# A change to a kernel

A Trainium2 kernel in raw Bass. Each change is traced through the code before it is run; then its result is given, and at the end why.

## The inputs

From the reference program:

~~~python
D_MODEL = 1024
BATCH = 1
SEQ = 512
DEPTH = 2
GRID_W = 64
CTX_LEN = 256
EPS = 1e-6
ATTN_Q_BLOCK = 128
NA_HEADS = 4
NA_HEAD_DIM = 64
NA_WIN_H = 8
NA_WIN_W = 16
NA_WIDTH = NA_HEADS * NA_HEAD_DIM
MLA_HEADS = 4
MLA_Q_RANK = 256
MLA_KV_RANK = 128
MLA_NOPE_DIM = 64
MLA_ROPE_DIM = 32
MLA_V_DIM = 64
MLA_WIDTH = MLA_HEADS * MLA_V_DIM
ROPE_THETA = 10000.0
GLA_HEADS = 4
GLA_DK = 64
GLA_DV = 128
GLA_KW = GLA_HEADS * GLA_DK
GLA_VW = GLA_HEADS * GLA_DV
GLA_GATE_RANK = 16
GLA_TAU = 16.0
GLA_CHUNK = 64
N_BRANCH = 3
N_EXPERTS = 16
EXPERT_FF = 1024
EC_CAPACITY = 2
IN_SIZES = (NA_WIDTH, NA_WIDTH, NA_WIDTH,
            MLA_Q_RANK, MLA_KV_RANK, MLA_ROPE_DIM,
            GLA_KW, GLA_KW, GLA_VW, GLA_GATE_RANK, GLA_GATE_RANK, GLA_VW,
            D_MODEL, D_MODEL, D_MODEL)
D_IN = sum(IN_SIZES)
kernel_name = 'hybrid_na_mla_gla_ec_diffusion_block'
_drawn_inputs = setup_inputs
def setup_inputs(seed: int = 0) -> dict:
    key = jax.random.key(seed)
    ks = iter(jax.random.split(key, 32))
    def nrm(shape, std):
        return jax.random.normal(next(ks), shape, jnp.float32) * std
    def gain(shape):
        return 1.0 + nrm(shape, 0.02)
    D = D_MODEL
    return {
        'x': nrm((BATCH, SEQ, D), 1.0),
        'c': nrm((BATCH, D), 1.0),
        'ctx': nrm((BATCH, CTX_LEN, D), 1.0),
        'c_ctx': nrm((D,), 1.0),
        'ada_w': nrm((DEPTH, D, 6 * D), 0.5 * D ** -0.5),
        'ada_b': nrm((DEPTH, 6 * D), 0.01),
        'norm1': gain((DEPTH, D)),
        'norm2': gain((DEPTH, D)),
        'w_in': nrm((DEPTH, D, D_IN), D ** -0.5),
        'na_rpb': nrm((DEPTH, NA_HEADS, 2 * NA_WIN_H - 1, 2 * NA_WIN_W - 1), 0.1),
        'mla_q_norm': gain((DEPTH, MLA_Q_RANK)),
        'mla_w_uq': nrm((DEPTH, MLA_Q_RANK, MLA_HEADS * (MLA_NOPE_DIM + MLA_ROPE_DIM)), MLA_Q_RANK ** -0.5),
        'mla_kv_norm': gain((DEPTH, MLA_KV_RANK)),
        'mla_w_ukv': nrm((DEPTH, MLA_KV_RANK, MLA_HEADS * (MLA_NOPE_DIM + MLA_V_DIM)), MLA_KV_RANK ** -0.5),
        'gla_w_af': nrm((DEPTH, GLA_GATE_RANK, GLA_KW), GLA_GATE_RANK ** -0.5),
        'gla_b_af': 1.0 + nrm((DEPTH, GLA_KW), 0.5),
        'gla_w_ab': nrm((DEPTH, GLA_GATE_RANK, GLA_KW), GLA_GATE_RANK ** -0.5),
        'gla_b_ab': 1.0 + nrm((DEPTH, GLA_KW), 0.5),
        'gla_o_norm': gain((DEPTH, GLA_DV)),
        'w_br_a': nrm((DEPTH, NA_WIDTH, D), NA_WIDTH ** -0.5),
        'w_br_b': nrm((DEPTH, MLA_WIDTH, D), MLA_WIDTH ** -0.5),
        'w_br_c': nrm((DEPTH, GLA_VW, D), GLA_VW ** -0.5),
        'w_out': nrm((DEPTH, D, D), D ** -0.5),
        'moe_router': nrm((DEPTH, D, N_EXPERTS), D ** -0.5),
        'moe_w_gate': nrm((DEPTH, N_EXPERTS, D, EXPERT_FF), D ** -0.5),
        'moe_w_up': nrm((DEPTH, N_EXPERTS, D, EXPERT_FF), D ** -0.5),
        'moe_w_down': nrm((DEPTH, N_EXPERTS, EXPERT_FF, D), EXPERT_FF ** -0.5),
        'final_norm': gain((D,)),
    }
def setup_inputs(seed=0):
    import zlib
    import numpy as np
    out = dict(_drawn_inputs(seed))
    spreads = {}
    factors = {'ada_b': 4.844,
     'norm1': 7.158,
     'norm2': 6.112,
     'na_rpb': 8.0,
     'mla_q_norm': 8.0,
     'mla_kv_norm': 8.0,
     'gla_o_norm': 8.0,
     'final_norm': 3.116}
    for name, (base, spread) in spreads.items():
        noise = np.random.default_rng([zlib.crc32(name.encode()), seed]).standard_normal(out[name].shape)
        drawn = base * np.exp(spread * noise) if base else spread * noise
        out[name] = __import__('jax').numpy.asarray(drawn.astype(out[name].dtype))
    for name, factor in factors.items():
        out[name] = (out[name] * factor).astype(out[name].dtype)
    return out
~~~

## The kernel

This version passes the check below. Parts that the changes do not touch are left out, as marked.

~~~python
from contextlib import ExitStack
import numpy as np
import concourse.bass as bass
from concourse import mybir
F32 = mybir.dt.float32
F32R = mybir.dt.float32r
ALU = mybir.AluOpType
ACT = mybir.ActivationFunctionType
AX_X = mybir.AxisListType.X
P = 128
D = 1024
KD = D // P
SEQ, CTX = 512, 256
TOK = SEQ + CTX
NT = TOK // P
# ... lines 16 to 26 left out
NCH = TOK // C
RANK = 16
E = 16
CAPL, CAPC = 2 * SEQ // E, 2 * CTX // E
# ... lines 31 to 33 left out
SLOTS, HI_SLOTS = 6, 3
# ... lines 35 to 43 left out
MT = 4 * KD
SPLITS = ([("w", 0)] + [("h", k) for k in range(KD)] + [("o", 0), ("o", 1), ("w", 1), ("o", 2), ("o", 3), ("w", 2)]
# ... lines 46 to 51 left out
def turned_after(i):
    j, rest = LOADS[i][0], LOADS[i][1:]
    return j - 1 if j and rest == ("gate", 0, 0) else j + 1 if j == GE - 2 and rest == ("down", 1, 1) else None
# ... lines 55 to 62 left out
LAT, CX = slice(CTX, TOK), slice(0, CTX)
R_AB, R_N1, R_N2, R_C, R_CC, R_QN, R_KVN, R_ON, R_BF, R_BB, R_ALL = 0, 48, 56, 64, 72, 80, 82, 83, 84, 86, 88
def constants():
# ... lines 66 to 77 left out
    for tile in range(SEQ // P):
        tok = tile * P + np.arange(P)
        for half, pos in enumerate((tok // GRID_W, tok % GRID_W)):
# ... lines 81 to 87 left out
def hybrid_kernel(nc, a, out):
    ctx = ExitStack()
    with ctx:
        def sb(name, shape):
            return ctx.enter_context(nc.sbuf_tensor(name, shape, F32))
        def sem(name):
            return ctx.enter_context(nc.semaphore(name))
        def sems(name):
            return [sem(f"{name}{l}") for l in range(DEPTH)]
        KB = 256
        x_sb = sb("x_sb", [P, NT, D])
        with (nc.sbuf_tensor("oT", [P, KD, TOK], F32) as oT, nc.sbuf_tensor("ring", [P, 2, 16 * KB], F32) as ring,
              nc.sbuf_tensor("arena", [P, 96 * KB], F32) as arena, nc.sbuf_tensor("hT", [P, KD, TOK], F32) as hT):
# ... lines 101 to 107 stand in the diff
            return ctx.enter_context(nc.sbuf_tensor(name, shape, F32R))
        sb("oT_and_ring", [P, 56 * KB])
        w_hi, w_lo = sbr("w_hi", [P, HI_SLOTS, GRAIN, 512]), sbr("w_lo", [P, SLOTS, GRAIN, 512])
        hidT_hi, hidT_lo = sbr("hidT_hi", [P, KD, ROWS]), sbr("hidT_lo", [P, KD, ROWS])
        xg_hi, xg_lo = sbr("xg_hi", [P, KD, GE, ROWS]), sbr("xg_lo", [P, KD, GE, ROWS])
        sb("rest_of_hT", [P, 18 * KB])
# ... lines 114 to 126 left out
        oTf = oT[:, :, :].rearrange("p a b -> p (a b)")
        ringf = ring[:, :, :].rearrange("p a b -> p (a b)")
        def carve(flat, kb, *dims):
            n = int(np.prod(dims))
            v = flat[:, int(kb * KB):int(kb * KB) + n]
            if len(dims) == 1:
                return v
            names = "abcd"[:len(dims)]
            return v.rearrange(f"p ({' '.join(names)}) -> p {' '.join(names)}",
                               **{c: d for c, d in zip(names, dims)})
        ar = arena[:, :]
# ... lines 138 to 143 left out
        xn2 = carve(oTf, 0, NT, D)
        vecs = carve(hTf, 22, P)
        g_v = carve(ar, 0, NT, H * DV)
        g_raw = carve(ar, 12, 4, TOK)
        g_og = carve(ar, 12, NT, H * DV)
        qd = carve(ar, 24, 2, 2, TOK)
        kd = carve(ar, 36, 2, 2, TOK)
# ... lines 151 to 157 left out
        softp = [carve(oTf, 0, TOK), carve(ar, 60, TOK)]
        g_log = [carve(oTf, 3, TOK), carve(ar, 63, TOK)]
        b_cum = [carve(oTf, 6, TOK), carve(ar, 66, TOK)]
        e_pos = [carve(oTf, 9, TOK), carve(ar, 69, TOK)]
        e_neg = [carve(oTf, 12, TOK), carve(ar, 72, TOK)]
        k_end = [carve(oTf, 15, TOK), carve(ar, 75, TOK)]
        aT = carve(oTf, 18, 2, TOK)
        scan_keep = carve(ar, 89, TOK)
        decay = sb("decay", [P, 2, 2, NCH])
        naqT, nakT = carve(ar, 0, 2, TOK), carve(ar, 6, 2, TOK)
# ... lines 168 to 172 left out
        dqnT, dkvnT = carve(ar, 56, 2, TOK), carve(ar, 62, TOK)
# ... lines 174 to 176 left out
        s_bias = carve(ar, 74, 2, SEQ)
        qT, kT = carve(ar, 0, H, TOK), carve(ar, 32, H, TOK)
        mv = carve(ar, 12, NT, H, DH)
        prob = carve(ar, 78, 2, TOK)
        probT = carve(ar, 84, 2, NT, P)
        o_tok = carve(ar, 90, NT, 256)
# ... lines 183 to 189 stand in the diff
        xg_sum = carve(hTf, 18, 2, GE * ROWS)
        hid = carve(ringf, 0, D)
        g_act = carve(ringf, 7, 2, 512)
        sel_l, selw_l = carve(ringf, 11, 4, GE, CAPL), carve(ringf, 15, 4, GE, CAPL)
        sel_c, selw_c = carve(ringf, 19, CT, GE, CAPC), carve(ringf, 20, CT, GE, CAPC)
        selT_l, selT_c = carve(ringf, 21, 2, SEQ), carve(ringf, 25, CTX)
# ... lines 196 to 198 left out
        fin = carve(ar, 4, SEQ // P, D)
        ps = [ctx.enter_context(nc.psum_tensor(f"ps{i}", [P, 512], F32)) for i in range(8)]
# ... lines 201 to 206 left out
        def ada_events(stage, point, points):
            h0, n, events = 2 * ada_first(stage), 2 * ADA[stage] * KD, []
            for i in range(n * point // points, n * (point + 1) // points):
                events.append((h0 + i // KD, i % KD))
                if i >= KD and i % KD == 3:
                    events.append((h0 + i // KD - 1, None))
            if point == points - 1:
                events.append((h0 + 2 * ADA[stage] - 1, None))
# ... lines 215 to 237 left out
        ring_at = {load[0:2]: n for n, load in enumerate(ring_loads)}
        def ring_view(n, w, rows=KD):
            return carve(ringf, 16 * (n % 2), rows, w)
        def segments(l):
            return (LAT, CX) if l < DEPTH - 1 else (LAT,)
        def q_tiles(l):
            return list(range(NT)) if l < DEPTH - 1 else list(range(CT, NT))
        def projections(l):
            jobs = {"gqk": [], "ga": [], "gv": [], "og": [], "naqk": [], "navdq": [], "dkv": []}
            for c in range(4):
                for seg in (segments(l) if c < 2 else (LAT, CX)):
                    jobs["gqk"].append((c * P, P, "F", seg, g_raw[:, c, seg], DH ** -0.5 if c < 2 else 1.0))
                    jobs["naqk"].append((c * P, P, "F", seg, (naqT if c < 2 else nakT)[:, c % 2, seg],
                                         DH ** -0.5 if c < 2 else 1.0))
            for d in range(2):
                for seg in (LAT, CX):
                    jobs["ga"].append((RANK * d, RANK, "F", seg, aT[0:RANK, d, seg], 1.0))
            for t in range(NT):
                jobs["gv"].append((0, 512, "T", t, g_v[:, t, :], 1.0))
                if t in q_tiles(l):
                    jobs["og"].append((0, 512, "T", t, g_og[:, t, :], 1.0))
                jobs["navdq"].append((0, 256, "T", t, nav[:, t, :], 1.0))
                if t in q_tiles(l):
                    jobs["navdq"].append((256, 256, "T", t, dqb[:, t, 0:QR], 1.0))
                jobs["dkv"].append((0, 160, "T", t, dqb[:, t, QR:DMLA], 1.0))
# ... lines 263 to 271 left out
        ring_in = [sem("ring_in0"), sem("ring_in1")]
# ... lines 273 to 292 left out
        p_up, p_act, p_dve = [sem(n) for n in ("p_up", "p_act", "p_dve")]
        o_up, o_ok, oT_up, oT_ok = [sem(n) for n in ("o_up", "o_ok", "oT_up", "oT_ok")]
        mla_ss, mla_ms, mla_root, mla_n = sem("mla_ss"), sem("mla_ms"), sem("mla_root"), sem("mla_n")
        mlaT_up, mlaT_ok = sem("mlaT_up"), sem("mlaT_ok")
# ... lines 297 to 303 stand in the diff
        lg_up, aff_exp, aff_sh, aff_ok, affT_up, top_ok, slot_up, slot_ok = (
            sem("lg_up"), sem("aff_exp"), sem("aff_sh"), sem("aff_ok"), sem("affT_up"), sem("top_ok"),
            sem("slot_up"), sem("slot_ok"))
        ex_in = [sem(f"ex_in{i}") for i in range(SLOTS)]
# ... lines 308 to 321 left out
        NQ = [len(q_tiles(l)) for l in range(DEPTH)]
        UNITS = [H * n for n in NQ]
        NORMS = [n for l in range(DEPTH) for n in (NT, NQ[l])] + [SEQ // P]
# ... lines 325 to 329 left out
        def ring_count(n):
            return 16 * sum(6 if ring_loads[i][0] == "m" else 1 for i in range(n % 2, n + 1, 2))
        def tile(t):
            return slice(t * P, (t + 1) * P)
# ... lines 334 to 337 left out
        def units(l):
            return [(h, t) for h in range(H) for t in q_tiles(l)]
# ... lines 340 to 343 left out
        def before(name, l):
            if name in ATTENTION:
                return sum(ATTENTION[name](i // 2) for i in range(l))
            return sum(COUNTS[name](i) if callable(COUNTS[name]) else COUNTS[name] for i in range(l))
        ATTENTION = {n: lambda l: UNITS[l] for n in ("s_up", "s_max", "s_exp", "p_up", "p_dve", "o_up", "o_ok")}
        ATTENTION |= {"p_act": lambda l: H * (NT - CT), "oT_up": lambda l: NQ[l], "oT_ok": lambda l: NQ[l]}
        TURNS = E // GE
        SPLIT = len(SPLITS) + 3 * (KD - 1)
        def split_count(l, kind, k, j=0):
# ... lines 353 to 358 stand in the diff
            cols = slice(q_tiles(l)[0] * P, TOK)
# ... lines 360 to 366 stand in the diff
            "mla_n": NT, "mlaT_up": lambda l: 2 * NSEG[l] + 2, "mlaT_ok": lambda l: 2 * NSEG[l] + 2,
            "qk_up": NT, "q_nope": NT, "qk_tok": NT, "qkT_up": NT, "qkT_act": lambda l: NQ[l], "qkT_dve": NT,
            "y_up": lambda l: 2 * NQ[l], "y_ok": lambda l: 2 * NQ[l],
# ... lines 370 to 380 left out
        COUNTS |= {n: lambda l: 24 * NSEG[l] for n in ("m_up", "m_sig", "m_ok")}
# ... lines 382 to 384 left out
        def _(sp):
            sp.dma_start(cst[:, :], a["constants"]).then_inc(cst_in, 16)
            def slot_read(n):
                kind, which, _ = ring_loads[n]
# ... lines 389 to 398 left out
            def expert_loads(l, g):
                for i, (j, matrix, half, part) in enumerate(LOADS):
# ... lines 401 to 404 left out
            for n, (kind, which, src) in enumerate(ring_loads):
# ... lines 406 to 412 left out
                if kind == "m":
                    l, j = which
                    for b in range(3):
                        c0 = O_M + b * D + j * P
                        at = M_AT[b]
                        sp.dma_start(ring_view(n, P, MT)[:, at:at + KD, :],
                                     a["w_in"][l][:, c0:c0 + P].rearrange("(k p) n -> p k n", p=P)).then_inc(ring_in[n % 2], 16)
                        sp.dma_start(ring_view(n, P, MT)[:, at + KD:w_tiles(b).stop, :],
                                     a[("w_br_a", "w_br_b", "w_br_c")[b]][l][:, j * P:(j + 1) * P].rearrange("(k p) n -> p k n", p=P)
                                     ).then_inc(ring_in[n % 2], 16)
                else:
                    sp.dma_start(ring_view(n, src.shape[1]), src.rearrange("(k p) n -> p k n", p=P)
                                 ).then_inc(ring_in[n % 2], 16)
# ... lines 426 to 430 left out
            sp.wait_ge(fin_ok, SEQ // P)
# ... lines 432 to 434 left out
        def _(pool):
            nc.gpsimd.memset(mst[:, 0:2, :], 1.0).then_inc(w_used, SLOTS)
            nc.gpsimd.memset(mst[:, 2:4, :], 1.0).then_inc(started, 1)
            for l in range(DEPTH):
# ... lines 439 to 449 left out
                for d, name in enumerate(("gla_w_af", "gla_w_ab")):
# ... lines 451 to 466 left out
        def _(pe):
            mm, tr = nc.tensor.matmul, nc.tensor.transpose
            def ring_entry(kind, which, width):
                n = ring_at[(kind, which)]
                pe.wait_ge(ring_in[n % 2], ring_count(n))
                return ring_view(n, width)
# ... lines 473 to 621 left out
            def attention(l, i):
# ... lines 623 to 626 left out
                def scores(u):
# ... lines 628 to 637 left out
                    mm(ps[2 * (u % 2) + 1][:, 0:CTX], q, kk[:, CX], start=True, stop=True).then_inc(s_up, 1)
# ... lines 639 to 650 left out
                def values(u):
# ... lines 652 to 658 left out
                    for kt in keys:
                        v = nav[:, kt, 64 * h:64 * h + 64] if i == 0 else mv[:, kt, h, :]
                        last = mm(ps[6 + u % O_BANKS[l]][:, 0:64], probT[:, u % 2, kt, :], v, start=kt == 0, stop=kt == keys[-1])
# ... lines 662 to 676 left out
                for ti, t in enumerate(q_tiles(l)):
# ... lines 678 to 683 left out
            def latent_heads(l):
                pe.wait_ge(mla_n, before("mla_n", l) + NT)
                n = 0
                for f in range(3):
                    for seg in ((LAT, CX) if f == 2 else segments(l)):
                        if n >= 4:
                            pe.wait_ge(mlaT_ok, before("mlaT_ok", l) + n - 3)
                        tiles = range(CT, NT) if seg is LAT else range(CT)
# ... lines 692 to 697 left out
                def up(t):
                    if t >= 2:
                        pe.wait_ge(qk_tok, before("qk_tok", l) + t - 1)
                    if t in q_tiles(l):
                        for k in range(2):
                            mm(ps[4 + 2 * (t % 2)][:, 0:H * DQK], dqnT[:, k, tile(t)], w_uq[:, k, :], start=k == 0, stop=k == 1)
                    mm(ps[5 + 2 * (t % 2)][:, :], dkvnT[:, tile(t)], w_ukv, start=True, stop=True).then_inc(qk_up, 1)
                def turn(t):
                    pe.wait_ge(qk_tok, before("qk_tok", l) + t + 1)
                    if t in q_tiles(l):
                        if t > q_tiles(l)[0]:
                            pe.wait_ge(qkT_act, before("qkT_act", l) + t - q_tiles(l)[0])
# ... lines 710 to 723 left out
            def merge(l):
                q = 0
                for j in range(KD):
                    n = ring_at[("m", (l, j))]
                    for si, seg in enumerate(segments(l)):
                        size = seg.stop - seg.start
                        for b, kts in enumerate(BRANCH_TILES):
                            if q >= 4:
                                pe.wait_ge(m_ok, before("m_ok", l) + q - 3)
                            if si == 0:
                                pe.wait_ge(part_lo, split_count(l, "w", b, j))
                            steps = ([(0, M_AT[b] + k, "h", k) for k in range(KD)]
                                     + [(1, M_AT[b] + KD + i, "o", k) for i, k in enumerate(kts)])
                            for bank, at, kind, k in steps:
                                if j == 0 and si == 0 and (kind == "o" or b == 0):
                                    pe.wait_ge(part_lo, split_count(l, kind, k))
                                x_hi, x_lo = (hT_hi, hT_lo) if kind == "h" else (oT_hi, oT_lo)
                                hi, lo = m_hi[:, at, :], m_lo[:, n % 2, at, :]
                                for i, (w, x) in enumerate(((hi, x_hi), (hi, x_lo), (lo, x_hi))):
                                    last = mm(ps[2 * (q % 4) + bank][:, 0:size], w, x[:, k, seg],
                                              start=i == 0 and k == (0, kts[0])[bank],
                                              stop=i == 2 and k == (KD - 1, kts[-1])[bank])
# ... lines 746 to 760 stand in the diff
                pe.wait_ge(y_ok, before("y_ok", l) + q)
                pe.wait_ge(grow_ok, before("grow_ok", l) + 4 * NSEG[l])
            def gate_rows(l, i):
                for n in range(2 * NSEG[l] * i, 2 * NSEG[l] * (i + 1)):
                    pe.wait_ge(diag_ok, before("diag_ok", l) + n + 1)
                    if n >= 2:
                        pe.wait_ge(grow_ok, before("grow_ok", l) + n - 1)
                    mm(ps[n % 2][:, :], ones, diag.rearrange("p a b -> p (a b)"), start=True, stop=True).then_inc(grow_up, 1)
            def route(l):
                for t in q_tiles(l):
                    for k in range(KD):
                        last = mm(ps[0][:, t * E:(t + 1) * E], hT[:, k, tile(t)], router[:, k, :], start=k == 0, stop=k == KD - 1)
                last.then_inc(lg_up, 1)
                pe.wait_ge(aff_ok, before("aff_ok", l) + 1)
                for t in q_tiles(l):
# ... lines 776 to 779 left out
                for t in q_tiles(l):
                    last = tr(ps[3][:, t * E:(t + 1) * E], slotT[0:E, tile(t)], ident[0:E, 0:E])
                last.then_inc(slot_up, 1)
            def experts(l):
# ... lines 784 to 786 left out
                def product(g, i, bank, x_hi, x_lo, k0, part):
                    pe.wait_ge(w_lo_ok, before("w_lo_ok", l) + g * PER_TURN + (i + 1))
                    for k in range(GRAIN):
                        hi, lo = w_hi[:, i % HI_SLOTS, k, :], w_lo[:, i % SLOTS, k, :]
                        for n, (x, w) in enumerate(((x_hi, hi), (x_lo, hi), (x_hi, lo))):
                            last = mm(bank[0:ROWS, :], x(k0 + k), w, start=part == 0 and k == 0 and n == 0,
# ... lines 793 to 802 left out
                def gather(g, dt):
# ... lines 804 to 808 left out
                    for t in range(4):
                        last = mm(bank[:, 0:GE * CAPL], xn2[:, CT + t, tile(dt)], sel_l[:, t, :, :].rearrange("p a b -> p (a b)"),
                                  start=t == 0, stop=t == 3)
                    for t in range(CT * has_ctx):
                        last = mm(bank[:, GE * CAPL:GE * ROWS], xn2[:, t, tile(dt)],
# ... lines 814 to 827 left out
                def scatter(g, q):
# ... lines 829 to 833 left out
                    t, cols = q_tiles(l)[q // 2], slice(512 * (q % 2), 512 * (q % 2) + 512)
                    if t >= CT:
                        for p in range(2):
                            last = mm(ps[6 + q % 2][:, :], selT_l[:, p, tile(t - CT)], ye_l[:, p, cols], start=p == 0, stop=p == 1)
                    else:
                        last = mm(ps[6 + q % 2][:, :], selT_c[:, tile(t)], ye_c[:, cols], start=True, stop=True)
                    last.then_inc(sc_up, 1)
                def turn(g, first, final):
                    pe.wait_ge(xg_lo_ok, before("xg_lo_ok", l) + g * KD + KD)
                    for i, (j, matrix, half, part) in enumerate(LOADS):
# ... lines 844 to 856 left out
                        if turned_after(i) is not None:
# ... lines 858 to 898 left out
        def _(act):
            do = nc.scalar.activation
# ... lines 901 to 905 left out
            def copies(l, name):
                for i, (_, width, kind, where, dst, scale) in enumerate(projections(l)[name]):
                    n = first_job(l, name) + i
                    if n % 2 == 0:
                        act.wait_ge(proj_up, before("proj_up", l) + n + 1)
                        m, size = (width, where.stop - where.start) if kind == "F" else (P, width)
                        do(dst, ps[n % 4][0:m, 0:size], ACT.Copy, scale=scale).then_inc(proj_act, 1)
            def squares(s, junk):
# ... lines 914 to 918 left out
                do(st[:, 16 + t0:16 + NT], st[:, 8 + t0:8 + NT], ACT.Sqrt).then_inc(nrm_root, 1)
# ... lines 920 to 925 left out
            def attention(l, i):
# ... lines 927 to 941 left out
                def copy(u):
# ... lines 943 to 947 left out
                    do(probT[:, u % 2, CT:NT, :].rearrange("p a b -> p (a b)"), ps[4][:, :], ACT.Copy).then_inc(p_act, 1)
# ... lines 949 to 953 left out
            for l in range(DEPTH):
                if l == 0:
                    act.wait_ge(vecs_ok, 1)
                    do(silc[:, :, :], vT[:, R_C:R_C + 16].rearrange("p (a b) -> p a b", a=2), ACT.Silu).then_inc(silu_ok, 1)
# ... lines 958 to 966 left out
                def softplus(u):
# ... lines 968 to 975 left out
                    link(do(sp, sp, ACT.Exp, scale=-1.0))
                    do(sp, sp, ACT.Ln, bias=1.0).then_inc(sp_ok, 1)
                def decays(u):
# ... lines 979 to 981 left out
                    do(e_pos[u % 2], b_cum[u % 2], ACT.Exp, scale=1.0 / 16).then_inc(g_exp, 1)
                    do(e_neg[u % 2], b_cum[u % 2], ACT.Exp, scale=-1.0 / 16).then_inc(g_exp, 1)
                def keys_end(u):
                    d, kt = u // 2, u % 2
                    for i in range(2):
                        act.wait_ge(ke_up, before("ke_up", l) + 2 * u + i + 1)
                        ts = slice(CT, NT) if i == 0 else slice(0, CT)
                        m = ts.stop - ts.start
                        do(ke_tok[:, d, ts, tile(kt)], ps[i][:, 0:m * P].rearrange("p (a b) -> p a b", a=m), ACT.Copy
# ... lines 991 to 1002 left out
                for ti, t in enumerate(q_tiles(l)):
                    do(g_og[:, t, :], g_og[:, t, :], ACT.Silu).then_inc(og_silu, 1)
                for ti, t in enumerate(q_tiles(l)):
# ... lines 1006 to 1008 left out
                    for odd in range(2):
                        do(g_o[:, ti % 2, odd:H:2, :], ps[2 + 2 * (ti % 2) + odd][:, 0:2 * P].rearrange("p (a b) -> p a b", a=2),
                           ACT.Copy).then_inc(go_copied, 1)
                    act.wait_ge(go_ms, before("go_ms", l) + ti + 1)
                    do(stm[:, 2, 0:H], stm[:, 1, 0:H], ACT.Sqrt).then_inc(go_root, 1)
# ... lines 1014 to 1017 left out
                for t in range(NT):
                    if t in q_tiles(l):
                        do(s_bias[:, t % 2, 0:QR], dqb[:, t, 0:QR], ACT.Square, accum_out=mst[:, 0, 6 + t:7 + t])
                    last = do(s_bias[:, t % 2, QR:QR + KVR], dqb[:, t, QR:QR + KVR], ACT.Square, accum_out=mst[:, 0, t:t + 1])
# ... lines 1022 to 1025 left out
                do(mst[:, 2, :], mst[:, 1, :], ACT.Sqrt).then_inc(mla_root, 1)
                n = 0
                for f in range(3):
                    for seg in ((LAT, CX) if f == 2 else segments(l)):
                        act.wait_ge(mlaT_up, before("mlaT_up", l) + n + 1)
                        dst = dkvnT[:, seg] if f == 2 else dqnT[:, f, seg]
                        do(dst, ps[n % 4][:, 0:seg.stop - seg.start], ACT.Copy, scale=col(R_QN + f)).then_inc(mlaT_ok, 1)
                        n += 1
                q0 = q_tiles(l)[0]
                for t in range(NT):
# ... lines 1036 to 1040 left out
                    if t >= q0:
                        w = DH if t >= CT else DQK
                        do(q_tok[:, :, 0:w], qs[:, :, 0:w], ACT.Copy)
                    do(k_tok[:, :, 0:DH], kv[:, :, 0:DH], ACT.Copy)
                    do(mv[:, t, :, :], kv[:, :, DH:128], ACT.Copy).then_inc(q_nope, 1)
                    if t >= q0:
                        act.wait_ge(qkT_up, before("qkT_up", l) + t + 1)
                        do(qT[0:DQK, :, tile(t)], ps[0][0:DQK, :].rearrange("p (h d) -> p h d", h=H), ACT.Copy,
# ... lines 1049 to 1051 left out
                def high_part(kind, k, j=0):
                    n = ring_at[("m", (l, j))]
                    if kind == "w":
                        act.wait_ge(ring_in[n % 2], ring_count(n))
                        if j:
                            act.wait_ge(m_up, before("m_up", l) + 3 * (NSEG[l] * j - 1) + k + 1)
                    raw, hi, _ = operand(l, n, kind, k)
                    do(hi, raw, ACT.Copy).then_inc(part_hi, 1)
# ... lines 1060 to 1062 left out
                for j in range(KD):
                    for seg in segments(l):
                        size = seg.stop - seg.start
                        for b in range(3):
                            act.wait_ge(m_up, before("m_up", l) + q + 1)
                            if q >= 2:
                                act.wait_ge(m_ok, before("m_ok", l) + q - 1)
                            do(sig[q % 2][:, 0:size], ps[2 * (q % 4)][:, 0:size], ACT.Sigmoid).then_inc(m_sig, 1)
# ... lines 1071 to 1079 stand in the diff
                            act.wait_ge(grow_up, before("grow_up", l) + n + 1)
                            cols = slice(512 * half, 512 * half + 512)
                            if i == 0:
                                do(gate_row[:, s, cols], ps[n % 2][:, :], ACT.Copy).then_inc(grow_ok, 1)
                            else:
                                r = slice(0, CAPL) if s == 0 else slice(CAPL, CAPL + CAPC)
                                do(gate5[r, cols], ps[n % 2][r, :], ACT.Copy).then_inc(grow_ok, 1)
# ... lines 1087 to 1091 left out
                do(aff[:, q0:NT, :], aff[:, q0:NT, :], ACT.Exp).then_inc(aff_exp, 1)
                has_ctx = NSEG[l] - 1
                ns = 2 + has_ctx
                def high(g, i):
# ... lines 1096 to 1098 left out
                    do(w_hi[:, i % HI_SLOTS, :, :], w_raw[i % SLOTS], ACT.Copy).then_inc(w_hi_ok, 1)
                def silu(g, j, half):
# ... lines 1101 to 1103 left out
                    do(g_act[0:ROWS, half, :], ps[2 * half][0:ROWS, :], ACT.Silu).then_inc(gu_silu, 1)
                def hidden_high(g, j):
                    if j:
                        act.wait_ge(w_used, before("w_used", l) + g * PER_TURN + used(j - 1, "down", 1))
                    for b in range(2):
                        act.wait_ge(hidT_up, before("hidT_up", l) + g * 8 + (2 * j + b + 1))
                        do(hidT_hi[:, 4 * b:4 * b + 4, :], ps[4 + b][:, 0:4 * ROWS].rearrange("p (a b) -> p a b", a=4), ACT.Copy
                           ).then_inc(hidT_act, 1)
                def gathered(g, dt):
# ... lines 1113 to 1115 left out
                    for s in range(1 + has_ctx):
                        c, n = ((0, CAPL), (CAPL, CAPC))[s]
                        last = do(xg_sum[:, dt % 2, GE * c:GE * (c + n)], ps[dt % 4][:, GE * c:GE * (c + n)], ACT.Identity,
# ... lines 1119 to 1121 left out
                    for s in range(1 + has_ctx):
                        c, n = ((0, CAPL), (CAPL, CAPC))[s]
                        last = do(xg_hi[:, dt, :, c:c + n], xg_sum[:, dt % 2, GE * c:GE * (c + n)].rearrange("p (a b) -> p a b", a=GE),
                                  ACT.Copy)
                    last.then_inc(xg_hi_ok, 1)
                def selection(g):
                    for p in range(2):
                        act.wait_ge(selT_up, before("selT_up", l) + g * ns + (p + 1))
                        do(selT_l[:, p, :], ps[6 + p][:, :], ACT.Copy).then_inc(selT_ok, 1)
                    if has_ctx:
                        act.wait_ge(selT_up, before("selT_up", l) + g * ns + 3)
                        do(selT_c, ps[5][:, 0:CTX], ACT.Copy).then_inc(selT_ok, 1)
                def turn(g, final):
                    for i in range(PER_TURN):
# ... lines 1136 to 1145 stand in the diff
                            gathered(g + 1, i - NEXT_GATHER)
                for i in range(HI_SLOTS):
                    high(0, i)
# ... lines 1149 to 1157 left out
        def _(dve):
# ... lines 1159 to 1164 left out
            def copies(l, name):
                for i, (_, width, kind, where, dst, scale) in enumerate(projections(l)[name]):
# ... lines 1167 to 1181 left out
            def modulation_rows(events):
                for h, k in events:
# ... lines 1184 to 1188 left out
                    if k is None:
# ... lines 1190 to 1267 left out
            for l in range(DEPTH):
# ... lines 1269 to 1418 left out
                if l == 0:
                    dve.wait_ge(ada_raw, 48)
                    biased(l, slice(16, 48))
                    gains(l, 1).then_inc(mod_late, 1)
                    dve.wait_ge(mod_late, 1)
                def low_part(kind, k, j=0):
                    dve.wait_ge(part_hi, split_count(l, kind, k, j))
                    raw, hi, lo = operand(l, ring_at[("m", (l, j))], kind, k)
                    v.tensor_tensor(lo, raw, hi.bitcast(F32), ALU.subtract).then_inc(part_lo, 1)
# ... lines 1428 to 1430 left out
                for j in range(KD):
                    for seg in segments(l):
                        size = seg.stop - seg.start
                        for b in range(3):
                            dve.wait_ge(m_sig, before("m_sig", l) + q + 1)
                            br = ps[2 * (q % 4) + 1][:, 0:size]
                            if b == 0:
                                v.tensor_tensor(yT[:, j, seg], sig[q % 2][:, 0:size], br, ALU.mult).then_inc(m_ok, 1)
                            else:
                                link(v.tensor_tensor(branch[:, 0:size], sig[q % 2][:, 0:size], br, ALU.mult))
                                v.tensor_tensor(yT[:, j, seg], yT[:, j, seg], branch[:, 0:size], ALU.add).then_inc(m_ok, 1)
                                if b == 1:
                                    dve.wait_ge(m_ok, before("m_ok", l) + q + 1)
                            if j < KD - 1 and seg is segments(l)[-1]:
                                low_part("w", b, j + 1)
                            q += 1
                def diagonals(i):
                    n = 2 * NSEG[l] * i
                    for s in range(NSEG[l]):
                        for half in range(2):
                            if n:
                                dve.wait_ge(grow_up, before("grow_up", l) + n)
                            m0 = 24 * i + 16 + 4 * half
# ... lines 1454 to 1460 stand in the diff
                for half in range(2):
                    cols = slice(512 * half, 512 * half + 512)
                    for t in q_tiles(l):
                        dve.wait_ge(y_up, before("y_up", l) + q + 1)
                        if q:
# ... lines 1466 to 1471 stand in the diff
                scaled(2 * l + 1, xn2)
                modulate(l, 1)
                dve.wait_ge(lg_up, before("lg_up", l) + 1)
# ... lines 1475 to 1477 left out
                v.tensor_tensor(aff[:, q0:NT, :], lg, st[:, 48 + q0:48 + NT].unsqueeze(2).to_broadcast([P, nt, E]), ALU.subtract
# ... lines 1479 to 1486 left out
                for i, seg in enumerate(segs):
                    last = v.tensor_copy(work[0:E, seg], ps[1 + i][0:E, 0:seg.stop - seg.start])
                link(last)
                for i, seg in enumerate(segs):
                    for _ in range((CAPL, CAPC)[i] // 8):
                        link(v.max(top8[0:E, i, :], work[0:E, seg]))
                        link(v.match_replace(work[0:E, seg], top8[0:E, i, :], work[0:E, seg], -1.0))
                cols = slice(q0 * P, TOK)
                link(v.tensor_scalar(chosen[0:E, cols], work[0:E, cols], 0.0, None, ALU.is_lt))
# ... lines 1496 to 1499 left out
                link(v.tensor_tensor(slotT[0:E, cols], slotT[0:E, cols], chosen[0:E, cols], ALU.mult))
                v.tensor_scalar(slotT[0:E, cols], slotT[0:E, cols], 1.0, None, ALU.subtract).then_inc(top_ok, 1)
# ... lines 1502 to 1512 left out
                def low(g, i):
                    dve.wait_ge(w_hi_ok, before("w_hi_ok", l) + g * PER_TURN + (i + 1))
                    v.tensor_tensor(w_lo[:, i % SLOTS, :, :], w_raw[i % SLOTS], w_hi[:, i % HI_SLOTS, :, :].bitcast(F32),
                                    ALU.subtract).then_inc(w_lo_ok, 1)
# ... lines 1517 to 1523 left out
                def hidden_low(g, j):
                    if j:
                        dve.wait_ge(w_used, before("w_used", l) + g * PER_TURN + used(j - 1, "down", 1))
                    for b in range(2):
                        dve.wait_ge(hidT_act, before("hidT_act", l) + g * 8 + (2 * j + b + 1))
                        v.tensor_tensor(hidT_lo[:, 4 * b:4 * b + 4, :], ps[4 + b][:, 0:4 * ROWS].rearrange("p (a b) -> p a b", a=4),
                                        hidT_hi[:, 4 * b:4 * b + 4, :].bitcast(F32), ALU.subtract).then_inc(hidT_dve, 1)
                def results(g, j, half):
                    cols = slice(512 * half, 512 * half + 512)
                    dve.wait_ge(w_used, before("w_used", l) + g * PER_TURN + used(j, "down", half))
                    r = 64 * (j % 2)
                    last = v.tensor_tensor(ye_l[r:r + 64, j // 2, cols], ps[6 + half][0:64, :], gate5[0:64, cols], ALU.mult)
                    if has_ctx:
                        last = v.tensor_tensor(ye_c[32 * j:32 * j + 32, cols], ps[6 + half][64:96, :], gate5[64:96, cols], ALU.mult)
# ... lines 1538 to 1556 left out
                def gathered_low(g, dt):
                    dve.wait_ge(xg_hi_ok, before("xg_hi_ok", l) + g * KD + (dt + 1))
                    for s in range(1 + has_ctx):
                        c, n = ((0, CAPL), (CAPL, CAPC))[s]
                        last = v.tensor_tensor(xg_lo[:, dt, :, c:c + n],
                                               xg_sum[:, dt % 2, GE * c:GE * (c + n)].rearrange("p (a b) -> p a b", a=GE),
                                               xg_hi[:, dt, :, c:c + n].bitcast(F32), ALU.subtract)
                    last.then_inc(xg_lo_ok, 1)
                def added(g, q):
                    t, cols = q_tiles(l)[q // 2], slice(512 * (q % 2), 512 * (q % 2) + 512)
                    dve.wait_ge(sc_up, before("sc_up", l) + g * nq + (q + 1))
                    v.tensor_tensor(x_sb[:, t, cols], x_sb[:, t, cols], ps[6 + q % 2][:, :], ALU.add).then_inc(x_ok, 1)
                def turn(g, first, final):
                    for i in range(PER_TURN):
                        j, matrix, half, part = LOADS[i]
                        if part == 1 and matrix == "up":
# ... lines 1573 to 1582 stand in the diff
                            one_hot(g + 1, False)
                        if not final and i == NEXT_SEL + 1:
                            weighted(g + 1)
                        if not final and i >= NEXT_GATHER:
# ... lines 1587 to 1606 left out
def kernel(**inputs):
# ... lines 1608 to 1615 left out
    out = nc.dram_tensor("out", (1, SEQ, D), F32, kind="ExternalOutput").ap()
# ... lines 1617 to 1619 left out
~~~

## The check

Each version is built for the chip and then run in the instruction-level simulator with its race detector on. The run must end, and the outputs must be finite and agree with the reference within bounds. A version can fail by a data race, a semaphore race, a deadlock, NaN or inf, wrong values, a read of memory that it has not written, or a refusal by the build. The simulator fills memory that was never written with NaN and refuses most reads of bytes that still belong to an earlier tile.

## Change 1, to the kernel above

~~~diff
--- before.py
+++ after.py
@@ -101,7 +101,7 @@
             pass
         with (nc.sbuf_tensor("oT_lo", [P, KD, TOK], F32R) as oT_lo, nc.sbuf_tensor("m_lo", [P, 2, MT, P], F32R) as m_lo,
               nc.sbuf_tensor("hT_hi", [P, KD, TOK], F32R) as hT_hi, nc.sbuf_tensor("oT_hi", [P, KD, TOK], F32R) as oT_hi,
-              nc.sbuf_tensor("arena_48_72", [P, 24 * KB], F32), nc.sbuf_tensor("m_hi", [P, MT, P], F32R) as m_hi,
+              nc.sbuf_tensor("yT_lo", [P, KD, TOK], F32R) as yT_lo, nc.sbuf_tensor("m_hi", [P, MT, P], F32R) as m_hi,
               nc.sbuf_tensor("arena_88_96", [P, 8 * KB], F32), nc.sbuf_tensor("hT_lo", [P, KD, TOK], F32R) as hT_lo):
             pass
         def sbr(name, shape):
@@ -183,7 +183,9 @@
         yT = carve(ar, 48, KD, TOK)
         sig, branch = [carve(ar, 88, SEQ), carve(ar, 90, SEQ)], carve(ar, 92, SEQ)
         gate_row = carve(ar, 88, 2, D)
-        diag, gated = carve(ar, 72, 4, P), carve(ar, 74, SEQ)
+        diag, gated = carve(ar, 24, 4, P), carve(ar, 26, SEQ)
+        out_hi_at = [t.rearrange("p (k n) -> p k n", n=512)
+                     for t in (m_hi[:, :, :].rearrange("p a b -> p (a b)"), oT_hi[:, :, :].rearrange("p a b -> p (a b)")[:, 8 * KB:24 * KB])]
         w_raw = [carve(ar, 24 + 8 * i, GRAIN, 512) for i in range(SLOTS)]
         work, chosen, slotT = carve(hTf, 6, TOK), carve(hTf, 9, TOK), carve(hTf, 12, TOK)
         ye_l, ye_c = carve(hTf, 6, 2, D), carve(hTf, 14, D)
@@ -297,7 +299,7 @@
         qkT_dve = sem("qkT_dve")
         qk_up, q_nope, qk_tok, qkT_up, qkT_act = (sem("qk_up"), sem("q_nope"), sem("qk_tok"), sem("qkT_up"),
                                                  sem("qkT_act"))
-        part_hi, part_lo = sem("part_hi"), sem("part_lo")
+        part_hi, part_lo, out_hi, out_lo = sem("part_hi"), sem("part_lo"), sem("out_hi"), sem("out_lo")
         m_up, m_sig, m_ok = sem("m_up"), sem("m_sig"), sem("m_ok")
         diag_ok, grow_up, grow_ok = sem("diag_ok"), sem("grow_up"), sem("grow_ok")
         y_up, y_ok = sem("y_up"), sem("y_ok")
@@ -353,6 +355,16 @@
             return before("part_lo", l) + (SPLITS.index((kind, k)) + 1 if j == 0 else len(SPLITS) + 3 * (j - 1) + k + 1)
         def w_tiles(b):
             return slice(M_AT[b], M_AT[b] + KD + len(BRANCH_TILES[b]))
+        def out_operands(l, half):
+            n, cols = ring_at[("out", (l, half))], slice(q_tiles(l)[0] * P, TOK)
+            out = []
+            for k in range(KD):
+                if half == 0:
+                    out.append((yT[:, k, cols], hT_hi[:, k, cols], yT_lo[:, k, cols]))
+                out.append((ring_view(n, 512)[:, k, :], out_hi_at[half][:, k, :], out_low(n)[:, k, :]))
+            return out
+        def out_low(n):
+            return m_lo[:, n % 2, :, :].rearrange("p a b -> p (a b)").rearrange("p (k n) -> p k n", n=512)
         def operand(l, n, kind, k):
             if kind == "w":
                 return ring_view(n, P, MT)[:, w_tiles(k), :], m_hi[:, w_tiles(k), :], m_lo[:, n % 2, w_tiles(k), :]
@@ -360,7 +372,7 @@
             return [t[:, k, cols] for t in ((hT, hT_hi, hT_lo) if kind == "h" else (oT, oT_hi, oT_lo))]
         COUNTS = {
             "vec_in": 160, "small_in": 48, "mla_in": 32, "rpb_landed": 16, "rpb_flat": 16, "bias_in": 128,
-            "part_hi": SPLIT, "part_lo": SPLIT,
+            "part_hi": SPLIT, "part_lo": SPLIT, "out_hi": 3 * KD, "out_lo": 3 * KD,
             "proj_up": lambda l: NJ[l], "proj_act": lambda l: (NJ[l] + 1) // 2, "proj_dve": lambda l: NJ[l] // 2,
             "z_up": 8, "z_act": 8, "z_dve": 8, "sp_ok": 4, "g_scan": 4, "g_exp": 8, "ke_ok": 4, "ke_up": 8, "ke_tok_ok": 8,
             "kv_up": 2 * KV_STEPS, "state_ok": 2 * KV_STEPS, "go_copied": lambda l: 2 * NQ[l],
@@ -746,15 +758,20 @@
                             last.then_inc(m_up, 1)
                             q += 1
                 pe.wait_ge(m_ok, before("m_ok", l) + q)
-                gate_rows(l, 0)
                 q = 0
                 for half in range(2):
-                    w = ring_entry("out", (l, half), 512)
+                    hi, lo = out_hi_at[half], out_low(ring_at[("out", (l, half))])
                     for t in q_tiles(l):
+                        if q == 2:
+                            gate_rows(l, 0)
                         if q >= 4:
                             pe.wait_ge(y_ok, before("y_ok", l) + q - 3)
                         for k in range(KD):
-                            last = mm(ps[2 + q % 4][:, :], yT[:, k, tile(t)], w[:, k, :], start=k == 0, stop=k == KD - 1)
+                            if t == q_tiles(l)[0]:
+                                pe.wait_ge(out_lo, before("out_lo", l) + (2 * KD + k + 1 if half else 2 * k + 2))
+                            for i, (y, w) in enumerate(((hT_hi, hi), (yT_lo, hi), (hT_hi, lo))):
+                                last = mm(ps[2 + q % 4][:, :], y[:, k, tile(t)], w[:, k, :], start=i == 0 and k == 0,
+                                          stop=i == 2 and k == KD - 1)
                         last.then_inc(y_up, 1)
                         q += 1
                 gate_rows(l, 1)
@@ -1071,9 +1088,17 @@
                             if j < KD - 1 and seg is segments(l)[-1]:
                                 high_part("w", b, j + 1)
                             q += 1
+                def out_high(half):
+                    n = ring_at[("out", (l, half))]
+                    act.wait_ge(ring_in[n % 2], ring_count(n))
+                    for raw, hi, _ in out_operands(l, half):
+                        do(hi, raw, ACT.Copy).then_inc(out_hi, 1)
+                act.wait_ge(m_ok, before("m_ok", l) + q)
+                out_high(0)
                 n = 0
                 for i in range(2):
                     if i == 1:
+                        out_high(1)
                         act.wait_ge(y_up, before("y_up", l) + 2 * NQ[l])
                     for s in range(NSEG[l]):
                         for half in range(2):
@@ -1136,10 +1161,10 @@
                         j, matrix, half, part = LOADS[i]
                         if part == 1 and matrix == "gate":
                             silu(g, j, half)
+                        if turned_after(i) is not None:
+                            hidden_high(g, turned_after(i))
                         if not final or i + HI_SLOTS < PER_TURN:
                             high(g, i + HI_SLOTS)
-                        if turned_after(i) is not None:
-                            hidden_high(g, turned_after(i))
                         if i == TURN_SEL:
                             selection(g)
                         if not final and i >= NEXT_GATHER:
@@ -1454,7 +1479,12 @@
                             v.tensor_tensor(diag, ident.unsqueeze(1).to_broadcast([P, 4, P]),
                                             modT[l][:, m0:m0 + 4, s:s + 1].to_broadcast([P, 4, P]), ALU.mult).then_inc(diag_ok, 1)
                             n += 1
+                def out_low_parts(half):
+                    for i, (raw, hi, lo) in enumerate(out_operands(l, half)):
+                        dve.wait_ge(out_hi, before("out_hi", l) + 2 * KD * half + i + 1)
+                        v.tensor_tensor(lo, raw, hi.bitcast(F32), ALU.subtract).then_inc(out_lo, 1)
                 dve.wait_ge(m_ok, before("m_ok", l) + q)
+                out_low_parts(0)
                 diagonals(0)
                 dve.wait_ge(grow_ok, before("grow_ok", l) + 2 * NSEG[l])
                 q = 0
@@ -1466,6 +1496,8 @@
                             dve.wait_ge(y_ok, before("y_ok", l) + q)
                         link(v.tensor_tensor(gated, ps[2 + q % 4][:, :], gate_row[:, 0 if t >= CT else 1, cols], ALU.mult))
                         v.tensor_tensor(x_sb[:, t, cols], x_sb[:, t, cols], gated, ALU.add).then_inc(y_ok, 1)
+                        if q == 1:
+                            out_low_parts(1)
                         q += 1
                 dve.wait_ge(y_ok, before("y_ok", l) + q)
                 diagonals(1)
@@ -1573,10 +1605,10 @@
                             hidden(g, j, half)
                         if part == 1 and matrix == "down":
                             results(g, j, half)
+                        if turned_after(i) is not None:
+                            hidden_low(g, turned_after(i))
                         if not final or i + HI_SLOTS < PER_TURN:
                             low(g, i + HI_SLOTS)
-                        if turned_after(i) is not None:
-                            hidden_low(g, turned_after(i))
                         if not first and i < nq:
                             added(g - 1, i)
                         if not final and i == NEXT_SEL:
~~~

### Trace

1. Hunks in order.
 - The placeholder `arena_48_72` becomes F32R `yT_lo`, [P, 8, 768].
 - `diag` and `gated` move from arena 72 and 74 to 24 and 26. `out_hi_at` gives two 8x512 views, in `m_hi` and in `oT_hi`.
 - New semaphores `out_hi` and `out_lo`.
 - New helpers `out_operands` and `out_low`.
 - Counts of `3 * KD` for both semaphores.
 - PE: `gate_rows(l, 0)` moves to q == 2. The output product becomes three F32R products in ps[2..5].
 - ACT: `out_high(0)` and `out_high(1)`, plus a wait on `m_ok`.
 - ACT expert turn: `hidden_high` goes before `high`.
 - DVE: `out_low_parts(0)` and `(1)`.
 - DVE expert turn: `hidden_low` goes before `low`.

2. Addresses. `oT` is 8*768*4 = 24 KiB, `ring` 32, `arena` 96, `hT` 24. The second layout is `oT_lo` 24, `m_lo` 2*32*128*4 = 32 KiB, `hT_hi` at arena 0-24, `oT_hi` at 24-48, `yT_lo` at 48-72, `m_hi` at 72-88. `yT = carve(ar, 48, KD, TOK)` is also 48-72, so `yT_lo` lies exactly over `yT`. The replaced placeholder had the same 24 KiB, so nothing shifts and no space is added.

3. Views. `m_hi` flattened is 4096 elements = 8x512. `oT_hi[..., 8*KB:24*KB]` is 2048:6144, also 4096, at arena 32-48. `diag` is 512 floats, 24-26; `gated` is 512 floats, 26-28. These are disjoint. `out_low(n)` is 4096 elements over ring slot n%2, the same bytes as `ring_view(n, 512)`. The lo parts are therefore subtracted in place, element for element, with `raw` and `lo` at identical addresses.

4. Legality. The ACT copies write F32R from F32; DVE reads `hi.bitcast(F32)` and writes an F32R `lo`. All SBUF operands start at partition 0, so both DVE inputs share a quadrant, as the Trainium skill's VectorE page asks. The PE takes F32R on both sides; the output is 512 fp32, one bank.

5. Do the new tenants arrive before the old readers leave? `hT_hi`, `m_hi` and `oT_hi` are read by the merge products. ACT now runs `act.wait_ge(m_ok, before("m_ok", l) + q)` with q = 24*NSEG. Each `m_ok` follows `m_sig`, which follows `m_up`. All merge matmuls are complete and all of `yT` is written before the first `do(hi, raw, ACT.Copy)`. DVE has the same wait before `out_low_parts(0)` and `diagonals(0)`, so `diag` over `oT_hi` is safe at its start.

6. Counts, half 0. Entries alternate yT k, w k, so entry 2k is y and 2k+1 is w. DVE waits `out_hi` i+1 and increments `out_lo`. The PE waits 2k+2: 2 at k=0, 10 at k=4, 16 at k=7. Both operands of k are then split. Half 1 has 8 entries; DVE waits 16+i+1, the PE 16+k+1, ending at 24. `3 * KD` = 24 matches the next layer's base.

7. The PE no longer calls `ring_entry("out", ...)`. Who waits for the load? `act.wait_ge(ring_in[n % 2], ring_count(n))` in `out_high`, then `out_hi` to DVE, then `out_lo` to the PE. The chain is complete, and it has the form of `high_part` and `low_part`. Reuse of the ring slot depends on `slot_read`, whose body is left out; `y_up` still marks the last PE read, after the ACT and DVE reads.

8. Layer 1. `cols` is 256:768, and `q_tiles` starts at 2, so the PE reads only split columns. `yT` for that layer is written only in LAT, which is the same range. No unwritten byte is read.

9. Can the moved `gate_rows(l, 0)` deadlock? The PE issues q=0 and q=1 into ps2 and ps3 after 16 low parts. DVE then runs `diagonals(0)`: the first needs no `grow_up`, each later one waits for n. At q == 2 the PE consumes them, writing ps0 and ps1. ACT has finished `out_high(0)` and copies them with `grow_ok`. DVE then proceeds to y q=0. The PE at q=4 needs y_ok 1, at q=5 y_ok 2. After q == 1 DVE runs `out_low_parts(1)`, needing ACT's `out_high(1)`, which follows the first 2*NSEG grow copies; those are available. NQ=6: half 1 starts at q=6, needs y_ok 3, reached once DVE finishes the split. NQ=4: half 1 starts at q=4, needs y_ok 1 and then `out_lo`. No cycle. The last trip, q=11 or 7, needs y_ok 9 or 5.

10. Half 1 rereads `hT_hi` and `yT_lo`, which nobody rewrites until `high(0, i)` fills `w_hi` at arena 0-24. ACT reaches that only after `y_up` of 2*NQ, so that overwrite is ordered.

11. PSUM. Banks 2-5 for y, 0-1 for gate rows. `y_ok` q-3 frees bank 2+q%4 and `grow_ok` n-1 frees bank n%2. Each chain starts at i == 0, k == 0 and stops at i == 2, k == 7; `gate_rows` between q=1 and q=2 interrupts no open chain. `gated` reuse waits `y_ok` q, and the inserted split follows that increment.

12. The expert reorder. ACT at load i now waits `hidT_up` before making hi of i+3. The PE's turn stands at its own `turned_after(i)` test, needing products up to i, whose parts were made at iteration i-3 or before. Its hidden rows come from earlier silu and `hidden`. DVE's `hidden_low` waits only `hidT_act` and the `down` of j-1. Products i+1 and i+2 are already split before this iteration, so delaying i+3 starves nothing the turn requires. The full LOADS order is left out, but nothing printed forms a cycle.

13. Expert loads. `w_raw[0]` is arena 24-32, now shared with `diag` and `gated`; `w_raw[1]` and `w_raw[2]` are 32-48, now out weights. Does an expert DMA start while these live? Previously 24-48 held only `oT_hi` and 48-72 `yT`, so a wait on `y_up` would have sufficed, and `diagonals(1)` and the last `gated` use come after `y_up`. A gate on `y_ok` alone would still precede `diagonals(1)`. The SP lines that gate the first expert loads are left out and not changed. If they wait past the second gate rows, it is ordered; if only on `y_up` or `m_ok`, it is a race. The printed lines do not settle this.

14. Weighing. The splits, counts, addresses and engine orders close from printed lines. The riskiest access is `diag`/`gated` at arena 24-28 against the DMA into `w_raw[0]`; its start is closed by `m_ok`, its end hangs on an unseen SP wait. No printed line shows a failure, so a pass is forecast, with a data race at that slot the leading alternative.

Verdict before the run: it passes the check (chance of passing: 69 in 100).

### Result

The version failed with a data race.

~~~text
RaceCondition: Single-core race (core 0)
WRITE(arena) without proper synchronization with prior op WRITE(arena) which is DVE instruction #874, but this WRITE is only synchronized with DVE instructions through #873. The current op is SDMA packets on HWDGE queue of SP (qSPDynamicHW) engines 0,1,2,3,4,5,6,7,8,9,10,11,12,13,14,15 (#84 on engine 0).
Prior Instruction I-18222 : DVE TensorTensor wait:S[grow_up]>=4 out=[dt.float32@arena_set+6144:[[24576, 128], [1, 512]]] in=[dt.float32@cst_set:[[896, 128], [0, 4], [1, 128]], dt.float32@modT0_set+80:[[96, 128], [2, 4], [0, 128]]] op=AluOpType.mult  update:S[diag_ok]++1
Current Instruction I-192 :  SP DMACopy out=[dt.float32@arena_set+6144:[[24576, 128], [512, 4], [1, 512]], R64[SP_bcreg0_lo:SP_bcreg0_hi]] in=[dt.float32@in_moe_w_gate_set:R[SP_tmp_190][[1024, 128], [131072, 4], [1, 512]], R64[SP_bcreg0_lo:SP_bcreg0_hi]] queue=qSPDynamicHW mode=Copy oob_is_err=True cce_op=AluOpType.bypass single_packet=False ant_dge_precooked=True  update:S[ex_in0]+=16
~~~

## Trying a fix

Step 13 found it: DVE #874, waiting `grow_up` >= 4, is the first `diag` write of `diagonals(1)`. The SP load, ordered only through DVE #873, fills `w_raw[0]` at the same element, 6144. The second `diag` needs bytes outside `w_raw`; 72 is free once `m_hi`'s readers finish.

~~~diff
--- before.py
+++ after.py
@@ -184,5 +184,5 @@
         sig, branch = [carve(ar, 88, SEQ), carve(ar, 90, SEQ)], carve(ar, 92, SEQ)
         gate_row = carve(ar, 88, 2, D)
-        diag, gated = carve(ar, 24, 4, P), carve(ar, 26, SEQ)
+        diag, gated = [carve(ar, 24, 4, P), carve(ar, 72, 4, P)], carve(ar, 26, SEQ)
         out_hi_at = [t.rearrange("p (k n) -> p k n", n=512)
                      for t in (m_hi[:, :, :].rearrange("p a b -> p (a b)"), oT_hi[:, :, :].rearrange("p a b -> p (a b)")[:, 8 * KB:24 * KB])]
@@ -783,5 +783,5 @@
                     if n >= 2:
                         pe.wait_ge(grow_ok, before("grow_ok", l) + n - 1)
-                    mm(ps[n % 2][:, :], ones, diag.rearrange("p a b -> p (a b)"), start=True, stop=True).then_inc(grow_up, 1)
+                    mm(ps[n % 2][:, :], ones, diag[i].rearrange("p a b -> p (a b)"), start=True, stop=True).then_inc(grow_up, 1)
             def route(l):
                 for t in q_tiles(l):
@@ -1477,5 +1477,5 @@
                                 dve.wait_ge(grow_up, before("grow_up", l) + n)
                             m0 = 24 * i + 16 + 4 * half
-                            v.tensor_tensor(diag, ident.unsqueeze(1).to_broadcast([P, 4, P]),
+                            v.tensor_tensor(diag[i], ident.unsqueeze(1).to_broadcast([P, 4, P]),
                                             modT[l][:, m0:m0 + 4, s:s + 1].to_broadcast([P, 4, P]), ALU.mult).then_inc(diag_ok, 1)
                             n += 1
~~~

The first rows keep arena 24, since `m_hi` still holds output weights. The second use 72, outside `w_raw`; DVE has by then waited for every `y_up`, and ACT reaches `hidT_hi` only after the second `grow_up`. `gated` at 26 is last read before the final `y_ok`, likely the increment the load waits for. Counts and space totals stay. The expert reorder, not yet reached when the run stopped, is the main remaining risk. Chance of passing: 85 in 100.

The patched version passed the check.

The run confirms that the race is gone and that no other fault shows in the check, the expert reorder included, though no run tested that reorder alone; the patched version was not run on a chip. The SP wait that orders the first expert load after the first `diag` rows and `gated` at arena 24-28 is left out, so that part rests on the message and on the passing run. The patch cures the fault with no added wait. It gives up no part of the change and no overlap that the printed lines show: only the second `diag` returns to arena 72, over output weights already read.

## Why change 1 failed

The rule is that a DMA that one engine issues into bytes that another engine still uses must be ordered after that use by a semaphore; it comes from the message and from the Trainium skill's architecture overview, by which engines run in parallel and synchronize only through semaphores. Before the change the address protected these lines: the six `w_raw` slots end at arena 72, where `diag` began. A chip could be harmed too: gate rows or expert weights could be corrupted.

The trace in hindsight. Step 13 reached the right bytes and asked the right question, then left it open, and step 14 forecast a pass. What step 13 did not draw from its own remarks is the likely outcome: no expert load had to wait for the second `diag` writes before the move, as the printed `w_raw` line and SLOTS = 6 show. An unchanged SP gate had no reason to cover them, which made a race the likelier outcome.

Step 14 treats `diag`/`gated` as one access whose end is open. They differ: the last read of `gated` is made by the add that raises the last `y_ok`, and the patched version still has it at 26, inside `w_raw[0]`. Step 5 closed only the start of the `diag` tenancy. Step 3 called the new places disjoint after comparing them with the split weights and each other alone.

Step 10 is wrong about `yT_lo`: it lies at 48-72, the bytes of `w_raw[3]` to `w_raw[5]`, so expert loads rewrite it and not `w_hi`; no race was reported there, and the patched version keeps it in place. Step 9 miscounts its last trip: the PE waits for `q - 3`, which is 8 or 4 and not 9 or 5, and this changes nothing in its conclusion. Step 14 says that the engine orders close from printed lines, but steps 7 and 12 themselves rest on `slot_read` and LOADS lines that are left out.

To carry over. When scratch moves into bytes that a later DMA fills, take the last write and read of that scratch, including second calls such as `diagonals(1)`, and ask whether the unchanged DMA gate orders the DMA after them; a gate that had no reason to wait for them at the old address may not.
